# A change to a kernel

A Trainium2 kernel in raw Bass. Each change is traced through the code before it is run; then its result is given, and at the end why.

## The inputs

From the reference program:

~~~python
D_MODEL = 2048
BATCH = 1
SEQ = 256
DEPTH = 2
N_MIXERS = 4
HEAD_DIM = 128
GROUP_WIDTH = D_MODEL // N_MIXERS
MIX_WIDTH = N_MIXERS * GROUP_WIDTH
N_HEADS = GROUP_WIDTH // HEAD_DIM
Q_BLOCK = 128
ROPE_THETA = 10000.0
RMS_EPS = 1e-6
NEG_INF = -1e30
CMP_LEN = 32
CMP_STRIDE = 16
CMP_HIDDEN = HEAD_DIM
SEL_LEN = 64
SEL_TOPN = 16
WINDOW = 512
FORCED_BONUS = 1e6
MLA_Q_RANK = 384
MLA_KV_RANK = 128
MLA_NOPE = 128
MLA_ROPE = 64
MLA_V = 128
IN_WIDTH = sum(width for _, width in IN_SPLITS)
DEPTH_2 = 1
HEAD_DIM_2 = 64
A_HEADS = 8
A_WIDTH = A_HEADS * HEAD_DIM_2
DILATED_PAIRS = ((128, 1), (512, 4), (2048, 16))
B_WIDTH = 512
CONV_WIDTH = 31
C_Q_HEADS = 16
C_KV_HEADS = 2
C_WIDTH = C_Q_HEADS * HEAD_DIM_2
C_WINDOW = 128
MIX_WIDTH_2 = A_WIDTH + B_WIDTH + C_WIDTH
IN_WIDTHS = (A_WIDTH, A_WIDTH, A_WIDTH,
             B_WIDTH, B_WIDTH,
             C_WIDTH, C_KV_HEADS * HEAD_DIM_2, C_KV_HEADS * HEAD_DIM_2)
IN_WIDTH_2 = sum(IN_WIDTHS)
BLOCK = 128
EPS = 1e-6
def setup_inputs(seed=0):
    out = dict(first_inputs(seed))
    for name, value in second_inputs(seed + 1).items():
        if name != "x":
            out[name + "_2"] = value
    return out
def setup_inputs(seed=0):
    import zlib
    import numpy as np
    out = dict(_drawn_inputs(seed))
    spreads = {}
    factors = {'nsa_cmp_pos_k': 22.356,
     'nsa_cmp_pos_v': 6.719,
     'mla_q_norm_g': 8.0,
     'mla_kv_norm_g': 7.518,
     'norm1_g_2': 8.0,
     'a_q_g_2': 8.0,
     'a_k_g_2': 8.0,
     'conv_b_2': 25.149,
     'conv_ln_g_2': 45.393,
     'conv_ln_b_2': 43.131,
     'c_q_g_2': 8.0,
     'c_k_g_2': 8.0,
     'c_sinks_2': 149.316,
     'norm2_g_2': 6.082}
    for name, (base, spread) in spreads.items():
        noise = np.random.default_rng([zlib.crc32(name.encode()), seed]).standard_normal(out[name].shape)
        drawn = base * np.exp(spread * noise) if base else spread * noise
        out[name] = jnp.asarray(drawn.astype(out[name].dtype))
    for name, factor in factors.items():
        out[name] = (out[name] * factor).astype(out[name].dtype)
    return out
~~~

## The kernel

This version passes the check below. Parts that the changes do not touch are left out, as marked.

~~~python
from contextlib import ExitStack
import numpy as np
import concourse.bass as bass
from concourse import mybir
P = 128
F32 = mybir.dt.float32
F32R = mybir.dt.float32r
BF16 = mybir.dt.bfloat16
ALU = mybir.AluOpType
ACT = mybir.ActivationFunctionType
AX = mybir.AxisListType.X
LAYERS = 2
DM = 2048
T = 256
# ... lines 15 to 28 left out
GN = 512
RAW_SLOTS = 4
SPLIT_SLOTS = 4
SLOT_UNITS = 4
PARTS = 8
BLOCKS = 4
OPERAND_ALIGN = 2048
# ... lines 36 to 64 left out
FEATURE_PAIRS = {"sb_q": (0, 1), "sb_k": (0, 1), "fox_q": (1, 0), "fox_k": (1, 0)}
# ... lines 66 to 69 left out
class Unit:
    def __init__(self, weight, pieces, kts, layout, pair, operand, ktiles, first, last):
        self.weight, self.pieces, self.kts, self.layout = weight, pieces, kts, layout
        self.pair, self.operand, self.ktiles, self.first, self.last = pair, operand, ktiles, first, last
        self.n = sum(w for _, w in pieces)
# ... lines 75 to 80 stand in the diff
    def unit(name, pieces, g, layout, j):
        source, pieces = ("w_small", ((0, N_SMALL),)) if name == "nsa_win_small" else (weight, pieces)
        return Unit(source, pieces, (2 * j, 2 * j + 1), layout, g % 2, "x", KT, j == 0, j == KT // 2 - 1)
    def features_unit(c0, half, pair, j):
        return Unit(weight, ((c0 + half * GN // 2, GN // 2),), range(4 * j, 4 * j + 4), "f", pair, "x", KT,
                    j == 0, j == KT // 4 - 1)
    units = []
# ... lines 88 to 94 left out
def output_unit(weight, g, pair, last_pair, first_pair=0):
# ... lines 96 to 98 left out
    units = [Unit("cmp_w1", ((0, 4 * HD),), (2 * j, 2 * j + 1), "cmp", None, "cmp",
                  CMP_STRIDE, j == 0, j == CMP_STRIDE // 2 - 1) for j in range(CMP_STRIDE // 2)]
    for first, slot in zip((0, SLOT_UNITS), CMP_SLOTS):
        slots[slot] = [u for pair in zip(slots[slot], units[first:first + SLOT_UNITS]) for u in pair]
# ... lines 103 to 105 left out
    units = [output_unit("w_out", g, pair, 7) for g in range(DM // GN) for pair in range(8)]
    units[6].after_mid = NG * 2
    for unit in units[-SEAM_UNITS:]:
        unit.by_rows = True
    return slots_of(units)
def output_slots_2():
    def passed(g, *pairs, of):
        return [output_unit("w_out_2", g, pair, of[-1], of[0]) for pair in pairs]
    early, both = (4, 5, 6, 7), (4, 5, 6, 7, 0, 1)
    late, last = (0, 1, 2, 3), (2, 3)
    slots = [passed(0, 4, 5, of=early), passed(0, 6, of=early), passed(0, 7, of=early) + passed(1, 4, 5, 6, of=early),
             passed(1, 7, of=early), passed(2, 4, 5, 6, 7, of=both), passed(3, 4, of=both),
             passed(3, 5, 6, 7, of=both), passed(2, 0, 1, of=both), passed(3, 0, 1, of=both),
             passed(0, 0, 1, of=late), passed(1, 0, 1, of=late), passed(0, 2, 3, of=late),
             passed(1, 2, 3, of=late), passed(2, 2, 3, of=last), passed(3, 2, of=last), passed(3, 3, of=last)]
# ... lines 121 to 132 left out
SLOTS_2 = slots_of(input_units("w_in_2", GROUPS_2)) + output_slots_2()
NSLOT_2 = len(SLOTS_2)
UNITS_2 = sum(len(s) for s in SLOTS_2)
def unit_of_2(slot, n):
# ... lines 137 to 145 stand in the diff
    def page(size, *names):
        nonlocal off
        for n in names:
            at[n] = off
        off += size
# ... lines 151 to 160 left out
    off = -(-off // OPERAND_ALIGN) * OPERAND_ALIGN
# ... lines 162 to 212 left out
    off = common_end
# ... lines 214 to 239 left out
    at["conv_wT"] = at["xn2"] + 15 * kb
    off = common_end
    page(44 * kb, "ah")
    page(44 * kb, "al")
# ... lines 244 to 249 stand in the diff
    with ExitStack() as ctx:
        at, end = pages(-(-nc.sbuf_base // 64) * 64)
        assert end <= nc.sbuf_usable_end, (end, nc.sbuf_usable_end)
        def sb(name, shape, dt=F32, where=None):
            return nc.alloc_sbuf_tensor_at(name, shape, dt, offset=at[where or name])
        def sem(name):
            return ctx.enter_context(nc.semaphore(name))
        raw = sb("raw", [P, RAW_SLOTS, 2, GN])
        cmp_raw = sb("cmp_raw", [P, CMP_RAW_SLOTS, 2, GN], where="ml")
        wh = sb("wh", [P, SPLIT_SLOTS, 2, GN], F32R)
        wl = sb("wl", [P, SPLIT_SLOTS, 2, GN], F32R)
        x = sb("x", [P, TB, DM])
        xs = sb("xs", [P, 2, KT, T], F32R, where="xh")
        xh, xl = xs[:, 0, :, :], xs[:, 1, :, :]
# ... lines 264 to 325 left out
        o_mix = {"sb": sb("o_sb", [P, TB, 512]), "nsa": sb("o_nsa", [P, TB, 512]),
                 "fox": sb("o_fox", [P, TB, 512]), "mla": sb("o_mla", [P, TB, 512])}
# ... lines 328 to 352 left out
        conv_sq, conv_stat = sb("conv_sq", [P, 4, T]), sb("conv_stat", [P, TB, P])
        conv_ms = nc.alloc_sbuf_tensor_at("conv_ms", [P, 2, TB], F32, offset=at["conv_stat"] + TB * P * 4)
        conv_raw = sb("conv_raw", [P, 512])
# ... lines 356 to 361 stand in the diff
        st = psum[:, 4:8, :].rearrange("p b c -> p (b c)")
        all_banks = psum[:, :, :].rearrange("p b c -> p (b c)")
        raw_loaded = [sem(f"raw_loaded{i}") for i in range(RAW_SLOTS)]
        cmp_raw_loaded = [sem(f"cmp_raw_loaded{i}") for i in range(CMP_RAW_SLOTS)]
        hi_done = sem("hi_done")
        lo_done = sem("lo_done")
        unit_used = sem("unit_used")
        stage_done = sem("stage_done")
        act_mid_done = sem("act_mid_done")
        dve_mid_done = sem("dve_mid_done")
        named = {}
        def s(name):
            if name not in named:
                named[name] = sem(name)
            return named[name]
# ... lines 377 to 403 left out
        def rows(weight, l):
            if weight in ("w_in", "w_out", "w_small", "cmp_w1"):
                return d[weight][bass.ds(l, 1), :, :].rearrange("a k n -> (a k) n")
            return d[weight][0, :, :]
# ... lines 408 to 412 left out
        class Place:
            def __init__(self, units, slots, loads, once, single):
                self.units, self.slots, self.loads, self.once, self.single = units, slots, loads, once, single
        layer_units = [unit for slot in LAYER_SLOTS for unit in slot]
        ring_units = [n for n, unit in enumerate(layer_units) if unit.layout != "cmp"]
        ring_number = {n: k for k, n in enumerate(ring_units)}
# ... lines 419 to 430 left out
        def after(units, slots):
            return Place(LAYERS * LAYER_UNITS + units, LAYERS * NSLOT + slots,
                         [LAYERS * LAYER_LOADS_RING + units // RAW_SLOTS] * RAW_SLOTS, 1, True)
        def raw_buffer(place, n, unit):
            if unit.layout == "cmp":
# ... lines 436 to 442 stand in the diff
            eng.sem_inc(wait_passed[name], 1)
        def shaped(buffer, unit):
            return buffer.rearrange("p a (b c) -> p (a b) c", b=2) if unit.layout == "f" else buffer
        def load_unit(sp, place, n, unit, src):
            if unit.layout == "cmp":
                j = cmp_units.index(n)
                if j < CMP_RAW_SLOTS:
                    sp.wait_ge(unit_used, SPLIT_SLOTS + place.units)
                else:
                    sp.wait_ge(lo_done, RAW_SLOTS + place.units + cmp_units[j - CMP_RAW_SLOTS] + 1)
            else:
                k = n if place.single else ring_number[n]
                before = k - RAW_SLOTS if place.single or k < RAW_SLOTS else ring_units[k - RAW_SLOTS]
                sp.wait_ge(lo_done, RAW_SLOTS + place.units + before + 1)
            stand_alone(sp, "sp")
            buffer, loaded, _ = raw_buffer(place, n, unit)
            buffer = shaped(buffer, unit)
            (c0, w), = unit.pieces
            sp.dma_start(buffer[:, 0:len(unit.kts), 0:w], src(unit, c0, w)).then_inc(loaded, 16)
        def split_high(place, n, unit):
            act = nc.scalar
            buffer, loaded, count = raw_buffer(place, n, unit)
            act.wait_ge(loaded, count)
            act.wait_ge(unit_used, place.units + n + 1)
            k = len(unit.kts)
            act.activation(shaped(wh[:, n % SPLIT_SLOTS], unit)[:, 0:k, 0:unit.n],
                           shaped(buffer, unit)[:, 0:k, 0:unit.n], ACT.Copy).then_inc(hi_done, 1)
        def split_low(place, n, unit):
            dve = nc.vector
            dve.wait_ge(hi_done, place.units + n + 1)
            k = len(unit.kts)
            buffer, _, _ = raw_buffer(place, n, unit)
            dve.tensor_tensor(out=shaped(wl[:, n % SPLIT_SLOTS], unit)[:, 0:k, 0:unit.n],
                              in0=shaped(buffer, unit)[:, 0:k, 0:unit.n],
                              in1=shaped(wh[:, n % SPLIT_SLOTS], unit)[:, 0:k, 0:unit.n].bitcast(F32),
                              op=ALU.subtract).then_inc(lo_done, 1)
        def multiply(place, n, unit, operand=None, pieces=None):
            pe = nc.tensor
            if unit.after_mid is not None:
                pe.wait_ge(act_mid_done, place.slots + unit.after_mid + 2)
                pe.wait_ge(dve_mid_done, place.slots + unit.after_mid + 2)
            if unit.after is not None:
                pe.wait_ge(s(unit.after), 1)
            if pieces is None:
                pe.wait_ge(lo_done, RAW_SLOTS + place.units + n + 1)
            slot = n % SPLIT_SLOTS
            if unit.layout == "cmp":
                for kk, b in enumerate(unit.kts):
                    o, lhsT = psum[0:2 * CMP_ROWS, 7, :], cmpT[:, b, 0:2 * CMP_ROWS]
                    pe.matmul(o, lhsT, wh[:, slot, kk, :], start=unit.first and kk == 0, stop=False)
                    ins = pe.matmul(o, lhsT, wl[:, slot, kk, :], start=False, stop=unit.last and kk == 1)
                ins.then_inc(unit_used, 1)
                return
            ah_, al_ = operands[operand or unit.operand]
            out_ = acc[unit.pair]
            for kk, kt in enumerate(unit.kts):
                if pieces is not None:
                    pieces(kk)
                first = unit.first and kk == 0
                last = unit.last and kk == len(unit.kts) - 1
                hi_w, lo_w = (shaped(w[:, slot], unit)[:, kk, 0:unit.n] for w in (wh, wl))
                if unit.layout == "t":
                    for tb in range(TB):
                        tok = slice(tb * P, (tb + 1) * P)
                        o = out_[:, tb, 0:unit.n]
                        pe.matmul(o, ah_[:, kt, tok], hi_w, start=first, stop=False)
                        pe.matmul(o, ah_[:, kt, tok], lo_w, start=False, stop=False)
                        ins = pe.matmul(o, al_[:, kt, tok], hi_w, start=False, stop=last)
                else:
                    for j in range(2):
                        o, f = out_[:, j, :], slice(j * P, (j + 1) * P)
                        pe.matmul(o.rearrange("p (i t) -> p i t", i=2), hi_w[:, f], xs[:, :, kt, :], start=first,
                                  stop=False, skip_group_check=True)
                        ins = pe.matmul(o[:, 0:T], lo_w[:, f], xh[:, kt, :], start=False, stop=last,
                                        skip_group_check=True)
            ins.then_inc(unit_used, 1)
        def multiply_rows(place, n, unit, tb, between=None):
            ah_, al_ = operands[unit.operand]
            slot, tok, o = n % SPLIT_SLOTS, slice(tb * P, (tb + 1) * P), acc[unit.pair][:, tb, 0:unit.n]
            if tb == 0:
                nc.tensor.wait_ge(lo_done, RAW_SLOTS + place.units + n + 1)
            for kk, kt in enumerate(unit.kts):
                if kk and between is not None:
                    between()
                hi_w, lo_w = wh[:, slot, kk, 0:unit.n], wl[:, slot, kk, 0:unit.n]
# ... lines 528 to 532 left out
        def pe_last_rows(place, n, units, name, updates):
            for tb in range(TB):
                for j, unit in enumerate(units):
# ... lines 536 to 538 left out
                    if tb == 1:
                        ins.then_inc(unit_used, 1)
                if tb == 0:
                    ins.then_inc(s("first_rows"), 1)
        def pe_first_rows(place, name, updates, units):
# ... lines 544 to 547 left out
            for n, unit in enumerate(units):
                nc.tensor.wait_ge(s(name + "_operand"), rows_signal(place, 1, n))
                multiply_rows(place, n, unit, 1).then_inc(unit_used, 1)
            for _ in pe_turn_block(name, updates, 1):
                pass
        def pe_stage(place, h, stage):
            pe = nc.tensor
            pe.wait_ge(act_mid_done, place.slots + h + 1)
            pe.wait_ge(dve_mid_done, place.slots + h + 1)
            stand_alone(pe, "pe")
            if stage is nothing:
                pe.sem_inc(stage_done, 1)
            else:
                stage().then_inc(stage_done, 1)
        def act_mid(place, h, units, mid):
            act = nc.scalar
            act.wait_ge(unit_used, SPLIT_SLOTS + place.units + units)
            act.wait_ge(stage_done, place.slots + h + 2)
            stand_alone(act, "act")
            mid()
            act.drain().then_inc(act_mid_done, 1)
        def dve_mid(place, h, units, mid):
            dve = nc.vector
            dve.wait_ge(unit_used, SPLIT_SLOTS + place.units + units)
            dve.wait_ge(stage_done, place.slots + h + 2)
            stand_alone(dve, "dve")
            mid()
            dve.drain().then_inc(dve_mid_done, 1)
        def nothing():
# ... lines 577 to 669 left out
        def pool_rstd(count, name, parts, sums=sq_sums, rstd=rstd):
# ... lines 671 to 679 left out
            pool.tensor_tensor(out=rstd[:, lo_:hi_], in0=sums[:, lo_:hi_],
                               in1=minus_half.to_broadcast([P, hi_ - lo_]), op=ALU.pow).then_inc(s(name + "_rstd"), 1)
# ... lines 682 to 763 left out
        def act_operand(place, name, part, updates=0):
# ... lines 765 to 768 left out
        def dve_operand(place, name, part, updates=0):
# ... lines 770 to 777 left out
        def act_first(place, name, updates, scratch, units):
# ... lines 779 to 782 left out
            else:
                act = nc.scalar
                act.wait_ge(raw_first, 16)
                act.activation(wh[:, 0, 0, :], raw[:, 0, 0, :], ACT.Copy).then_inc(first_high, 1)
# ... lines 787 to 789 left out
                act.wait_ge(raw_loaded[0], 16)
                act.activation(wh[:, 0, 1, :], raw[:, 0, 1, :], ACT.Copy).then_inc(hi_done, 1)
# ... lines 792 to 807 left out
        def dve_first(place, name, updates, units, update, last_group):
# ... lines 809 to 813 left out
            if not updates:
# ... lines 815 to 823 left out
                dve.wait_ge(hi_done, 1)
                first_low_part(1).then_inc(lo_done, 1)
# ... lines 826 to 866 left out
        def pe_first_units(place, units):
# ... lines 868 to 872 left out
            def first(kk):
                if kk == 0:
                    pe.wait_ge(s("first_operand"), 1)
                else:
                    next(block_0)
                    pe.wait_ge(s("pre_operand"), 1)
                    pe.wait_ge(lo_done, RAW_SLOTS + 1)
            def second(kk):
                if kk == 0:
                    pe.wait_ge(s("pre_operand"), 2)
                    pe.wait_ge(lo_done, RAW_SLOTS + 2)
# ... lines 884 to 895 left out
        def act_mix_high(place, name, hi, kt0, bank):
            nc.scalar.activation(hi[:, kt0:kt0 + 4, :].rearrange("p k t -> p (k t)"),
                                 st[:, bank * 512:bank * 512 + 1024], ACT.Copy).then_inc(s(name + "_mix_high"), 1)
# ... lines 899 to 906 left out
        def ffn_place(i):
            a = after(UNITS_2, NSLOT_2)
            return Place(a.units + i * FFN_UNITS, a.slots + i * FFN_SLOTS,
# ... lines 910 to 923 stand in the diff
            def layer_src(l):
                return lambda unit, c0, w: weight_src(unit, l, c0, w)
            sp.dma_start(ident[:, :], d["c_ident"]).then_inc(ident_loaded, 16)
            def load_x(c0, c1, loaded):
                sp.dma_start(x[:, :, c0:c1], d["x"][0].rearrange("(b p) n -> p b n", p=P)[:, :, c0:c1])\
                    .then_inc(loaded, 16)
            def load_first():
                src = weight_src(LAYER_SLOTS[0][0], 0, *LAYER_SLOTS[0][0].pieces[0])
                load_x(0, 2 * P, x_first)
                sp.dma_start(raw[:, 0, 0:1, :], src[:, 0:1, :]).then_inc(raw_first, 16)
                sp.dma_start(raw[:, 0, 1:2, :], src[:, 1:2, :]).then_inc(raw_loaded[0], 16)
                load_x(2 * P, GN, x_loaded[0])
            for l in range(LAYERS):
                place = in_layer(l)
                for n in load_order():
# ... lines 939 to 944 left out
                    if l == 0 and n == PARTS - 1:
                        for dst, name in CONSTS[POOL_CONSTS:]:
                            sp.dma_start(dst, d[name]).then_inc(consts_loaded, 16)
            place, n = after(0, 0), 0
            for slot in SLOTS_2:
                for unit in slot:
                    load_unit(sp, place, n, unit, layer_src(0))
                    n += 1
            with sp.Fori(0, FFN_STEPS) as i:
                place = ffn_place(i)
# ... lines 955 to 967 stand in the diff
            sp.dma_start(out[P:T, 3 * GN:], x[:, 1, 3 * GN:]).then_inc(last_stored, 16)
            sp.wait_ge(out_stored, 16 * 3)
            sp.wait_ge(last_stored, 16 * 2)
        @block.gpsimd
        def _(pool):
            def load(dst, src, signal):
                pool.dma_start(dst, src, allow_slow_non_contiguous=True).then_inc(signal, 16)
# ... lines 975 to 978 left out
            for l in range(LAYERS):
                place = in_layer(l)
                def row(name):
# ... lines 982 to 984 left out
                pool.wait_ge(act_mid_done, place.slots + 1)
                pool.wait_ge(dve_mid_done, place.slots + 1)
                pool.wait_ge(stage_done, place.slots + 1)
                def load_bias(i):
                    off = 0
# ... lines 990 to 1011 left out
                for i in range(1, len(BIAS_GROUPS)):
                    pool.wait_ge(dve_mid_done, place.slots + 2 * BIAS_GROUPS[i - 1] + 3)
# ... lines 1014 to 1024 left out
            pool.wait_ge(act_mid_done, place.slots + 1)
            pool.wait_ge(dve_mid_done, place.slots + 1)
# ... lines 1027 to 1050 left out
            for i, g in ((0, 0), (0, 1), (1, 0)):
                pool.wait_ge(dve_mid_done, down_place(i).slots + g + 2)
# ... lines 1053 to 1055 left out
        def _(pe):
            pe.sem_inc(unit_used, SPLIT_SLOTS)
            pe.sem_inc(stage_done, 1)
            pe.wait_ge(ident_loaded, 16)
            for l in range(LAYERS):
# ... lines 1061 to 1232 left out
                def both(first, second):
# ... lines 1234 to 1283 left out
            def small_scores(qT, kT, first, mask):
                def place_product(parity, i, blk, start):
                    c = 2 * parity + i
                    half = slice(64 * parity, 64 * parity + 64)
                    c0, n = (c * T, T) if blk else (1024 + c * P, P)
# ... lines 1289 to 1318 left out
            def c_values(group):
                for kb in range(TB):
                    for parity in (0, 1):
                        o, c0 = value_rows(parity), (1024 + 2 * parity * P if kb else 2 * parity * T)
# ... lines 1323 to 1329 left out
            def a_values(first):
                for kb in range(TB):
                    for i in range(2):
                        for parity in (0, 1):
                            j, c = first + 2 * i + parity, 2 * parity + i
                            o, c0 = value_rows(parity)[:, i, :], (1024 + c * P if kb else c * T)
# ... lines 1336 to 1361 left out
            def both(first, second):
# ... lines 1363 to 1391 left out
            def turn_act():
                return pe_turn_mix(act_a, 0)
            def ffn_step(i, first):
                pl = ffn_place(i)
                for n, unit in enumerate(gate_up_units()):
# ... lines 1397 to 1403 left out
                    if n + 1 in FFN_SLOT_ENDS:
                        h = FFN_SLOT_ENDS.index(n + 1)
                        pe_stage(pl, h, turn_act if h == 0 and not first else nothing)
            ffn_step(0, True)
# ... lines 1408 to 1418 stand in the diff
                        pe.matmul(o, ah[:, kt, tok], hi_w, start=False, stop=False)
                        pe.matmul(o, ah[:, kt, tok], lo_w, start=False, stop=False)
                        ins = pe.matmul(o, al[:, kt, tok], hi_w, start=False, stop=unit.last)
                        if tb:
                            ins.then_inc(unit_used, 1)
                    if tb == 0:
# ... lines 1425 to 1442 stand in the diff
            after_unit, after_signal = {}, {}
            act.wait_ge(ident_loaded, 16)
            act.activation(hid_pos, ident[:, 0:2], ACT.Copy)
            class Splits:
                def __init__(self, place, slots):
                    self.place, self.units = place, [unit for slot in slots for unit in slot]
                    self.n = len(slots[0]) + len(slots[1])
                def next(self):
                    n, self.n = self.n, self.n + 1
                    split_high(self.place, n, self.units[n])
                    after_unit.get(n, nothing)()
# ... lines 1454 to 1466 left out
            for l in range(LAYERS):
                place = in_layer(l)
                act_first(place, "pre", l, xn, LAYER_SLOTS[0] + LAYER_SLOTS[1])
                def latent_squares():
                    act.wait_ge(layer_loads, 16 * LAYER_LOADS * place.once)
                    act.activation(w_uq_hi[:, :, :].rearrange("p t n -> p (t n)"),
                                   w_uq[:, :, :].rearrange("p t n -> p (t n)"), ACT.Copy).then_inc(s("mla_high"), 1)
# ... lines 1474 to 1485 left out
                def latent_values_high():
                    act.activation(w_ukv_hi[:, :], w_ukv[:, :], ACT.Copy).then_inc(s("mla_high"), 1)
# ... lines 1488 to 1497 left out
                def hidden_silu():
                    both = st[:, 1536:1536 + 32].rearrange("p (i c) -> p i c", i=2)
# ... lines 1500 to 1551 left out
                def high(name, kt0):
# ... lines 1553 to 1592 left out
            def softmax(name, sink=False, divide=True):
# ... lines 1594 to 1599 left out
                act.wait_ge(s(name + "_factor"), 1)
                for blk, base, n in ((0, 1024, P), (1, 0, T)):
                    for h in range(4):
                        part = prob2[:, base + h * n:base + (h + 1) * n]
# ... lines 1604 to 1610 stand in the diff
            def conv_gate_sigmoid():
                for tb in range(TB):
                    ins = act.activation(tmp2[:, tb, :], acc[1][:, tb, :], ACT.Sigmoid, scale=x_rstd[:, tb:tb + 1])
                ins.then_inc(s("b_gate2"), 1)
# ... lines 1615 to 1626 left out
            def conv_high():
                act.activation(mh2[:, 4:8, :], conv_sq[:, :, :], ACT.Copy).then_inc(s("conv_high2"), 1)
# ... lines 1629 to 1648 left out
            slots_with_mids(splits, SLOTS_2, {
                0: lambda: (act.activation(ident_r[:, :], ident[:, :], ACT.Copy), act.wait_ge(block2_loads, 16 * BLOCK2_LOADS),
                            act.activation(count_hi[:, :], log_count[:, :], ACT.Copy).then_inc(s("count_hi2"), 1)),
# ... lines 1652 to 1681 left out
            def ffn_step(i, first):
                pl = ffn_place(i)
                for n, unit in enumerate(units):
# ... lines 1685 to 1693 left out
                    elif n == 7:
                        act_mid(pl, 0, FFN_SLOT_ENDS[0], nothing if first else lambda: act_turned(i))
                    elif n == 11:
                        act_mid(pl, 1, FFN_SLOT_ENDS[1], gate_part)
# ... lines 1698 to 1716 stand in the diff
                return dve.tensor_tensor(out=out_, in0=in0, in1=in1, op=op)
            def flat(t):
                return t.rearrange("p a b -> p (a b)")
            dve.sem_inc(lo_done, RAW_SLOTS)
            dve.sem_inc(dve_mid_done, 1)
# ... lines 1722 to 1750 left out
            class Splits:
                def __init__(self, place, slots):
                    self.place, self.units = place, [unit for slot in slots for unit in slot]
                    self.n = len(slots[0]) + len(slots[1])
                def next(self):
                    n, self.n = self.n, self.n + 1
                    split_low(self.place, n, self.units[n])
                    after_unit.get(n, nothing)()
# ... lines 1759 to 1772 left out
            for l in range(LAYERS):
# ... lines 1774 to 1783 left out
                def features(name, dst, half):
                    pair, part = FEATURE_PAIRS[name][half], dst[:, 2 * half:2 * half + 2, :]
# ... lines 1786 to 1949 left out
                def low(name, kt0):
# ... lines 1951 to 1983 left out
                    14: lambda: (dve.tensor_copy(flat(o_mix["sb"][:, :, :]), st[:, 0:1024]),
                                 dve_scaled_out(o_mix["mla"], st[:, 1024:2048]),
                                 scaled_features("fox_q", fox_qT, 8, 0)),
# ... lines 1987 to 2058 left out
            def sinks_sum(name, divide=False):
# ... lines 2060 to 2070 left out
                tt(p1, p1, bc(factor[:, 4:8], T), ALU.mult)
                tt(p0, p0, bc(factor[:, 0:4], P), ALU.mult)
            def factors(name):
                dve.reciprocal(factor, den)
# ... lines 2075 to 2081 stand in the diff
            def dve_taps(n):
                dve.wait_ge(s("conv_h2"), 1)
                conv_taps(done[0], done[0] + n)
                done[0] += n
# ... lines 2086 to 2092 left out
            def conv_mean_square():
                dve.tensor_scalar(out=conv_ms[:, 0, :], in0=st[:, 1536:1536 + TB], scalar1=1.0 / 512, scalar2=EPS,
                                  op0=ALU.mult, op1=ALU.add).then_inc(s("conv_ms2"), 1)
# ... lines 2096 to 2116 left out
            def last_output():
                tt(x[:, :, 3 * GN:], acc[1], x[:, :, 3 * GN:], ALU.add).then_inc(x_ready, 1)
# ... lines 2119 to 2142 left out
                11: lambda: (sinks_max("c10", 8), head_sums("aq2", 512), mid_taps(11), sinks_sum("c10", True)),
                12: lambda: head_scale("aq2", 1, 512, split_heads(aqn)),
                13: lambda: (sinks_max("c14", 12), head_sums("ak2", 512), out_low("c10", 12), mid_taps(13),
                             sinks_sum("c14", True)),
                14: lambda: head_scale("ak2", 0, 512, split_heads(akn)),
                15: lambda: out_low("c14", 14),
                17: lambda: (softmax_max("a0"), mid_taps(17), softmax_sum("a0")),
                18: lambda: add_output(0),
                19: lambda: (softmax_max("a4"), out_low("a0", 0), add_output(1), mid_taps(19), softmax_sum("a4")),
# ... lines 2152 to 2175 left out
            def ffn_step(i, first):
                pl = ffn_place(i)
# ... lines 2178 to 2187 left out
                        dve_mid(pl, 1, FFN_SLOT_ENDS[1], nothing)
            ffn_step(0, True)
            with dve.Fori(1, FFN_STEPS) as i:
                ffn_step(i, False)
# ... lines 2192 to 2214 stand in the diff
    def rope(pos, half):
        inv = (np.float32(10000.0) ** (-np.arange(half, dtype=np.float32) / np.float32(half))).astype(np.float32)
        ang = pos.astype(np.float32)[:, None] * inv[None, :]
# ... lines 2218 to 2234 left out
    for low in (0, CMP_ROWS):
# ... lines 2236 to 2274 left out
~~~

## The check

Each version is built for the chip and then run in the instruction-level simulator with its race detector on. The run must end, and the outputs must be finite and agree with the reference within bounds. A version can fail by a data race, a semaphore race, a deadlock, NaN or inf, wrong values, a read of memory that it has not written, or a refusal by the build. The simulator fills memory that was never written with NaN and refuses most reads of bytes that still belong to an earlier tile. The race detector takes semaphore waits and drains, with what follows from them, as order. Queue order serves between TensorE's matmuls and transposes, except in the row-tile case below; on another engine it does not order a compute instruction's write after an earlier compute instruction's read, whatever the distance. It also counts as data races, when nothing orders them, two engines on one PSUM bank and 32-partition quadrant, reads included; two matmuls from different row tiles of one tiling mode into one bank and quadrant; and two Pool instructions in which different Q7 cores both read or both write the same 16 partitions, the cores being counted from each operand's start partition. A wait on an engine's compute instruction covers its earlier compute instructions. Most reads of SBUF or PSUM bytes last written under another tensor's name are refused, padding included.

## Change 1, to the kernel above

~~~diff
--- before.py
+++ after.py
@@ -75,6 +75,7 @@
         self.after_mid = None
         self.after = None
         self.by_rows = False
+        self.raw = self.part = None
 def slots_of(units):
     return [units[i:i + SLOT_UNITS] for i in range(0, len(units), SLOT_UNITS)]
 def input_units(weight, groups):
@@ -137,9 +138,55 @@
     return sum(len(s) for s in SLOTS_2[:slot]) + n
 FFN_STEPS = DFF // GN
 FFN_KT = DFF // P
-DOWN_KTS = [(2 * j, 2 * j + 1) for j in range(20)] + [(40 + j,) for j in range(4)]
-DOWN_UNITS = len(DOWN_KTS)
+SEVEN_PAIRS = (4, 7, 10, 13, 16, 19)
+SEVEN_BATCH = 3
+DOWN_MIDDLE = "CCCSCCSCCSCCSCCSCS"
+EIGHT_FIRST = 2
 LAST_ROWS = 4
+class DownPlan:
+    def __init__(self):
+        self.units, self.raws, self.released = [], [], []
+        eights = [pair for pair in range(20) if pair not in SEVEN_PAIRS]
+        first, middle = eights[:EIGHT_FIRST], iter(eights[EIGHT_FIRST:])
+        sevens = iter(range(len(SEVEN_PAIRS)))
+        for g in range(2):
+            for pair in first:
+                self.eight(g, (2 * pair, 2 * pair + 1), pair == first[0], False)
+        for kind in DOWN_MIDDLE:
+            if kind == "S":
+                self.seven(next(sevens))
+            else:
+                pair = next(middle)
+                for g in range(2):
+                    self.eight(g, (2 * pair, 2 * pair + 1), False, False)
+        self.last_seven_end = max(n for n, unit in enumerate(self.units) if unit.part is not None) + 1
+        self.halves_end = []
+        for g in range(2):
+            for j in range(LAST_ROWS):
+                self.eight(g, (40 + j,), False, j == LAST_ROWS - 1)
+            self.halves_end.append(len(self.units))
+        assert self.last_seven_end == len(self.units) - 2 * LAST_ROWS
+        assert len(self.units) % SPLIT_SLOTS == 0 and len(self.raws) % RAW_SLOTS == 0
+    def load(self, g, kts, released):
+        self.raws.append((g, kts))
+        self.released.append(released)
+        return len(self.raws) - 1
+    def eight(self, g, kts, first, last):
+        unit = Unit("w_down_2", ((0, GN),), kts, "t", g, "act", FFN_KT, first, last)
+        unit.raw = self.load(g, kts, len(self.units))
+        self.units.append(unit)
+    def seven(self, j):
+        pair, n = SEVEN_PAIRS[j], len(self.units)
+        kts = (2 * pair, 2 * pair + 1)
+        raws = [self.load(0, kts, n + 2), self.load(1, kts, n + 1)]
+        assert raws[0] % 2 == 0
+        for part, raw in enumerate((raws[0], raws[1], raws[0], None)):
+            unit = Unit("w_down_2", ((0, GN),), kts, "s", j, "act", FFN_KT, j == 0, j == len(SEVEN_PAIRS) - 1)
+            unit.part, unit.raw = part, raw
+            self.units.append(unit)
+DOWN = DownPlan()
+DOWN_UNITS = len(DOWN.units)
+SECOND_SUMS = 25
 def pages(base):
     kb = 1024
     at, off = {}, base
@@ -244,6 +291,11 @@
     at["xn3"] = at["al"]
     page(4 * kb, "silu")
     page(4 * kb, "act")
+    at["raw_more"] = at["raw"] - 2 * kb
+    at["sum_high"], at["sum_low"] = at["xh"], at["xh"] + 12 * kb
+    at["act_whole"] = at["mix_one"] = off
+    at["mix_two"] = off + 2 * kb
+    page(6 * kb, "act_whole_end")
     ffn_end = off
     return at, max(layers_end, block2_end, ffn_end)
 def build(nc, d, out):
@@ -356,6 +408,12 @@
         ah, al = sb("ah", [P, FFN_KT, T], F32R), sb("al", [P, FFN_KT, T], F32R)
         xn3 = sb("xn3", [P, DM])
         silu, act_a = sb("silu", [P, TB, 512]), sb("act", [P, TB, 512])
+        raw_more = sb("raw_more", [P, 1 + 2 * RAW_SLOTS, GN])
+        n_sevens = len(SEVEN_PAIRS)
+        sum_high, sum_low = sb("sum_high", [P, n_sevens, 4, P], F32R), sb("sum_low", [P, n_sevens, 4, P], F32R)
+        sums = sb("sums", [P, n_sevens, 4, P], where="sum_low")
+        act_whole = sb("act_whole", [P, SEVEN_BATCH, 2, T])
+        mix_one, mix_two = sb("mix_one", [P, GN]), sb("mix_two", [P, GN])
         psum = ctx.enter_context(nc.psum_tensor("psum", [P, 8, 512], F32))
         acc = [psum[:, 0:2, :], psum[:, 2:4, :]]
         accf = [a.rearrange("p b c -> p (b c)") for a in acc]
@@ -436,7 +494,7 @@
                 j = cmp_units.index(n)
                 loads = (place.once - 1) * (len(cmp_units) // CMP_RAW_SLOTS) + j // CMP_RAW_SLOTS + 1
                 return cmp_raw[:, j % CMP_RAW_SLOTS], cmp_raw_loaded[j % CMP_RAW_SLOTS], 16 * loads
-            k = n if place.single else ring_number[n]
+            k = unit.raw if unit.raw is not None else n if place.single else ring_number[n]
             return raw[:, k % RAW_SLOTS], raw_loaded[k % RAW_SLOTS], 16 * (place.loads[k % RAW_SLOTS] + k // RAW_SLOTS + 1)
         wait_passed = {name: sem(f"{name}_wait_passed") for name in ("sp", "pe", "act", "dve", "pool")}
         def stand_alone(eng, name):
@@ -910,14 +968,64 @@
                          [q + i * (FFN_UNITS // RAW_SLOTS) for q in a.loads], 1, True)
         def down_place(i):
             a = after(UNITS_2 + FFN_STEPS * FFN_UNITS, NSLOT_2 + FFN_STEPS * FFN_SLOTS + 1)
-            return Place(a.units + i * 2 * DOWN_UNITS, a.slots + i * 2,
-                         [q + i * (2 * DOWN_UNITS // RAW_SLOTS) for q in a.loads], 1, True)
+            return Place(a.units + i * DOWN_UNITS, a.slots + i * 2,
+                         [q + i * (len(DOWN.raws) // RAW_SLOTS) for q in a.loads], 1, True)
         def gate_up_units():
             return [Unit(w, ((0, GN),), (2 * j, 2 * j + 1), "t", i, "x", KT, j == 0, j == KT // 2 - 1)
                     for i, w in enumerate(("w_gate_2", "w_up_2")) for j in range(KT // 2)]
-        def down_units(g):
-            return [Unit("w_down_2", ((0, GN),), kts, "t", g, "act", FFN_KT, j == 0, j == 23)
-                    for j, kts in enumerate(DOWN_KTS)]
+        def seven_number(i, unit):
+            return i * n_sevens + unit.pair
+        def seven_operands(unit):
+            a, b = unit.kts
+            hi, lo = slice(0, P), slice(P, T)
+            def of_sum(which):
+                return sum_high[:, unit.pair, which, :], sum_low[:, unit.pair, which, :]
+            return (((ah[:, a, hi], al[:, a, hi], 4), (ah[:, b, hi], al[:, b, hi], 0)),
+                    (of_sum(2) + (6,), of_sum(3) + (2,)),
+                    (of_sum(0) + (7,), (ah[:, b, lo], al[:, b, lo], 1)),
+                    (of_sum(1) + (5,),))[unit.part]
+        def multiply_seven(place, n, unit):
+            pe = nc.tensor
+            pe.wait_ge(lo_done, RAW_SLOTS + place.units + n + 1)
+            for k, (x_hi, x_lo, bank) in enumerate(seven_operands(unit)):
+                o, hi_w, lo_w = psum[:, bank, :], wh[:, n % SPLIT_SLOTS, k, :], wl[:, n % SPLIT_SLOTS, k, :]
+                first, last = unit.first and bank >= 4, unit.last and bank >= 4
+                pe.matmul(o, x_hi, hi_w, start=first, stop=False)
+                pe.matmul(o, x_hi, lo_w, start=False, stop=False)
+                ins = pe.matmul(o, x_lo, hi_w, start=False, stop=last)
+            ins.then_inc(unit_used, 1)
+        def seven_high(place, i, n, unit):
+            act = nc.scalar
+            if unit.part == 0:
+                return split_high(place, n, unit)
+            act.wait_ge(s("weight_sums"), 2 * seven_number(i, unit) + (2 if unit.part == 2 else 1))
+            if unit.part < 3:
+                return split_high(place, n, unit)
+            act.wait_ge(unit_used, place.units + n + 1)
+            act.activation(wh[:, n % SPLIT_SLOTS, 0, :], raw_more[:, 0, :], ACT.Copy).then_inc(hi_done, 1)
+        def seven_low(place, i, n, unit):
+            dve = nc.vector
+            if unit.part == 3:
+                dve.wait_ge(hi_done, place.units + n + 1)
+                dve.tensor_tensor(out=wl[:, n % SPLIT_SLOTS, 0, :], in0=raw_more[:, 0, :],
+                                  in1=wh[:, n % SPLIT_SLOTS, 0, :].bitcast(F32), op=ALU.subtract).then_inc(lo_done, 1)
+                return
+            split_low(place, n, unit)
+            if unit.part:
+                return
+            k = unit.raw
+            b11, b21, b12, b22 = (1 + 2 * (k % RAW_SLOTS) + j for j in range(4))
+            dve.wait_ge(raw_loaded[k % RAW_SLOTS + 1], 16 * (place.loads[k % RAW_SLOTS + 1] + k // RAW_SLOTS + 1))
+            dve.drain()
+            dve.tensor_tensor(out=raw_more[:, b11, :], in0=raw_more[:, b12, :], in1=raw_more[:, b11, :], op=ALU.subtract)
+            dve.drain()
+            dve.tensor_tensor(out=raw_more[:, 0:b12 + 1:b12, :],
+                              in0=raw_more[:, b22, :].unsqueeze(1).to_broadcast([P, 2, GN]),
+                              in1=raw_more[:, b11:b12 + 1:2, :], op=ALU.subtract)
+            dve.drain().then_inc(s("weight_sums"), 1)
+            dve.tensor_tensor(out=raw_more[:, b21, :], in0=raw_more[:, b21, :], in1=raw_more[:, 0, :],
+                              op=ALU.subtract)
+            dve.drain().then_inc(s("weight_sums"), 1)
         block = ctx.enter_context(nc.Block())
         @block.sync
         def _(sp):
@@ -955,13 +1063,15 @@
                 for n, unit in enumerate(gate_up_units()):
                     load_unit(sp, place, n, unit, lambda unit, c0, w: rows(unit.weight, 0).rearrange(
                         "(t p) n -> p t n", p=P)[:, unit.kts[0]:unit.kts[-1] + 1, bass.ds(i * GN, GN)])
-            with sp.Fori(0, 2) as i:
+            down_rows = d["w_down_2"][0, :, :].rearrange("(t p) n -> p t n", p=P)
+            for i in range(2):
                 place = down_place(i)
-                for g in range(2):
-                    for j, unit in enumerate(down_units(g)):
-                        load_unit(sp, place, g * DOWN_UNITS + j, unit, lambda unit, c0, w: rows(unit.weight, 0).rearrange(
-                            "(t p) n -> p t n", p=P)[:, unit.kts[0]:unit.kts[-1] + 1,
-                                                     bass.ds(i * (2 * GN) + g * GN, GN)])
+                for k, (g, kts) in enumerate(DOWN.raws):
+                    before = k - RAW_SLOTS if k < RAW_SLOTS else DOWN.released[k - RAW_SLOTS]
+                    sp.wait_ge(lo_done, RAW_SLOTS + place.units + before + 1)
+                    sp.dma_start(raw[:, k % RAW_SLOTS, 0:len(kts), :],
+                                 down_rows[:, kts[0]:kts[-1] + 1, (2 * i + g) * GN:(2 * i + g + 1) * GN])\
+                        .then_inc(raw_loaded[k % RAW_SLOTS], 16)
             sp.wait_ge(s("last_rows_ready"), 1)
             sp.dma_start(out[0:P, 3 * GN:], x[:, 0, 3 * GN:]).then_inc(last_stored, 16)
             sp.wait_ge(dve_mid_done, down_place(1).slots + 3)
@@ -1408,11 +1518,11 @@
             with pe.Fori(1, FFN_STEPS) as i:
                 ffn_step(i, False)
             def down_last(pl):
-                units = list(enumerate(down_units(1)))[DOWN_UNITS - LAST_ROWS:]
+                units = list(enumerate(DOWN.units))[DOWN_UNITS - LAST_ROWS:]
                 for tb in range(TB):
                     tok = slice(tb * P, (tb + 1) * P)
-                    for j, unit in units:
-                        n, (kt,) = DOWN_UNITS + j, unit.kts
+                    for n, unit in units:
+                        (kt,) = unit.kts
                         o, hi_w, lo_w = acc[1][:, tb, :], wh[:, n % SPLIT_SLOTS, 0, :], wl[:, n % SPLIT_SLOTS, 0, :]
                         if tb == 0:
                             pe.wait_ge(lo_done, RAW_SLOTS + pl.units + n + 1)
@@ -1425,18 +1535,28 @@
                         ins.then_inc(s("last_first_rows"), 1)
             for i in range(2):
                 pl = down_place(i)
-                for g in range(2):
-                    last_rows = LAST_ROWS if i == 1 and g == 1 else 0
-                    for j, unit in enumerate(down_units(g)[:DOWN_UNITS - last_rows]):
-                        if i == 0 and g == 0 and unit.kts[0] == FFN_KT - 4:
-                            pe.wait_ge(act_mid_done, down_place(0).slots + 1)
-                            pe.wait_ge(dve_mid_done, down_place(0).slots + 1)
-                        multiply(pl, g * DOWN_UNITS + j, unit)
-                        if i == 0 and g == 0 and j == SLOT_UNITS - 1:
-                            pe_stage(ffn_place(FFN_STEPS), 0, turn_act)
-                    if last_rows:
-                        down_last(pl)
-                    pe_stage(pl, g, nothing)
+                for n, unit in enumerate(DOWN.units[:DOWN_UNITS - LAST_ROWS * i]):
+                    if n == EIGHT_FIRST:
+                        pe.wait_ge(dve_mid_done, (ffn_place(FFN_STEPS) if i == 0 else pl).slots + 1)
+                    if unit.part is None:
+                        multiply(pl, n, unit)
+                    else:
+                        if unit.part == 0:
+                            if i == 0 and unit.pair == 0:
+                                pe.wait_ge(act_mid_done, down_place(0).slots + 1)
+                                pe.wait_ge(dve_mid_done, down_place(0).slots + 1)
+                            if i == 0 and unit.pair % SEVEN_BATCH == 0:
+                                pe.wait_ge(s("sums_low"), unit.pair // SEVEN_BATCH + 1)
+                            if i == 1 and unit.pair == 0:
+                                pe.wait_ge(s("sevens_added"), 1)
+                        multiply_seven(pl, n, unit)
+                    if i == 0 and n == SLOT_UNITS - 1:
+                        pe_stage(ffn_place(FFN_STEPS), 0, turn_act)
+                    if n + 1 == DOWN.halves_end[0]:
+                        pe_stage(pl, 0, nothing)
+                if i == 1:
+                    down_last(pl)
+                pe_stage(pl, 1, nothing)
         @block.scalar
         def _(act):
             act.sem_inc(act_mid_done, 1)
@@ -1604,7 +1724,7 @@
                         act.activation(part, part, ACT.Copy, scale=factor[:, blk * 4 + h:blk * 4 + h + 1])
             def out_high(name, kt0):
                 act.activation(mh2[:, kt0:kt0 + 2, :].rearrange("p k t -> p (k t)"), st[:, 1536:2048], ACT.Copy)\
-                    .then_inc(s(name + "_out_high"), 1)
+                    .then_inc(s("out_high2"), 1)
             def a_values_scaled():
                 for tb in range(TB):
                     act.activation(av[:, tb, :], acc[1][:, tb, :], ACT.Copy, scale=x_rstd[:, tb:tb + 1])
@@ -1698,19 +1818,29 @@
             ffn_step(0, True)
             with act.Fori(1, FFN_STEPS) as i:
                 ffn_step(i, False)
+            def sums_high(batch):
+                part = slice(batch * SEVEN_BATCH, (batch + 1) * SEVEN_BATCH)
+                act.wait_ge(s("sums_formed"), batch + 1)
+                act.activation(sum_high[:, part, :, :], sums[:, part, :, :], ACT.Copy).then_inc(s("sums_high"), 1)
             for i in range(2):
                 pl = down_place(i)
-                for n, unit in enumerate(down_units(0) + down_units(1)):
-                    split_high(pl, n, unit)
+                for n, unit in enumerate(DOWN.units):
+                    if unit.part is None:
+                        split_high(pl, n, unit)
+                    else:
+                        seven_high(pl, i, n, unit)
                     if i == 0 and n == SLOT_UNITS - 1:
                         act_mid(ffn_place(FFN_STEPS), -1, 0, nothing)
                     elif i == 0 and n == 2 * SLOT_UNITS - 1:
                         act_mid(ffn_place(FFN_STEPS), 0, SLOT_UNITS, lambda: act_turned(FFN_STEPS))
+                        sums_high(0)
+                    elif i == 0 and n == SECOND_SUMS:
+                        sums_high(1)
                     elif n == SLOT_UNITS - 1:
                         act_mid(pl, -1, 0, nothing)
-                    elif n == DOWN_UNITS + SLOT_UNITS - 1:
-                        act_mid(pl, 0, DOWN_UNITS, nothing)
-            act_mid(down_place(1), 1, 2 * DOWN_UNITS, nothing)
+                    elif n == DOWN_UNITS - 1:
+                        act_mid(pl, 0, DOWN.halves_end[0], nothing)
+            act_mid(down_place(1), 1, DOWN_UNITS, nothing)
         @block.vector
         def _(dve):
             def tt(out_, in0, in1, op):
@@ -2075,7 +2205,7 @@
                 dve.drain().then_inc(s(name + "_factor"), 1)
                 splits.next()
             def out_low(name, kt0):
-                dve.wait_ge(s(name + "_out_high"), 1)
+                dve.wait_ge(s("out_high2"), ("c00", "c04", "c10", "c14", "a0", "a4").index(name) + 1)
                 tt(ml2[:, kt0:kt0 + 2, :].rearrange("p k t -> p (k t)"), st[:, 1536:2048],
                    mh2[:, kt0:kt0 + 2, :].rearrange("p k t -> p (k t)").bitcast(F32), ALU.subtract)
             done = [0]
@@ -2192,23 +2322,78 @@
             def down_out(i, g):
                 part = slice((2 * i + g) * GN, (2 * i + g + 1) * GN)
                 tt(x[:, :, part], acc[g], x[:, :, part], ALU.add)
+            def form_sums(batch):
+                first, part = SEVEN_PAIRS[batch * SEVEN_BATCH], slice(batch * SEVEN_BATCH, (batch + 1) * SEVEN_BATCH)
+                step = SEVEN_PAIRS[1] - SEVEN_PAIRS[0]
+                chosen = slice(first, first + step * (SEVEN_BATCH - 1) + 1, step)
+                high, low = (a.rearrange("p (k two) t -> p k two t", two=2)[:, chosen, :, :].bitcast(F32)
+                             for a in (ah[:, :, :], al[:, :, :]))
+                tt(act_whole[:, :, :, :], high, low, ALU.add)
+                dve.drain()
+                a11, a21 = act_whole[:, :, 0, 0:P], act_whole[:, :, 0, P:T]
+                a12, a22 = act_whole[:, :, 1, 0:P], act_whole[:, :, 1, P:T]
+                tt(sums[:, part, 0, :], a21, a22, ALU.add)
+                tt(sums[:, part, 2, :], a11, a21, ALU.subtract)
+                dve.drain()
+                tt(sums[:, part, 1, :], sums[:, part, 0, :], a11, ALU.subtract)
+                dve.drain()
+                tt(sums[:, part, 3, :], a12, sums[:, part, 1, :], ALU.subtract)
+                dve.drain().then_inc(s("sums_formed"), 1)
+            def sums_rest(batch):
+                part = slice(batch * SEVEN_BATCH, (batch + 1) * SEVEN_BATCH)
+                dve.wait_ge(s("sums_high"), batch + 1)
+                tt(sum_low[:, part, :, :], sums[:, part, :, :], sum_high[:, part, :, :].bitcast(F32), ALU.subtract)\
+                    .then_inc(s("sums_low"), 1)
+            def add_sevens(i, piece):
+                left, right = (slice((2 * i + g) * GN, (2 * i + g + 1) * GN) for g in range(2))
+                both = slice(left.start, right.stop)
+                if piece == 0:
+                    dve.tensor_copy(out=mix_one[:, :], in_=psum[:, 4, :])
+                    dve.drain()
+                    tt(x[:, 0, left], mix_one[:, :], x[:, 0, left], ALU.add)
+                    tt(mix_two[:, :], psum[:, 5, :], mix_one[:, :], ALU.add)
+                    dve.drain()
+                elif piece == 1:
+                    tt(x[:, 0, right], mix_two[:, :], x[:, 0, right], ALU.add)
+                    tt(mix_one[:, :], psum[:, 6, :], mix_two[:, :], ALU.add)
+                    dve.drain()
+                elif piece == 2:
+                    row = x[:, 1, both].rearrange("p (g n) -> p g n", g=2)
+                    tt(row, mix_one[:, :].unsqueeze(1).to_broadcast([P, 2, GN]), row, ALU.add)
+                    dve.drain()
+                else:
+                    tt(x[:, :, right], psum[:, 7, :].unsqueeze(1).to_broadcast([P, 2, GN]), x[:, :, right], ALU.add)
+                    dve.drain().then_inc(s("sevens_added"), 1)
             for i in range(2):
                 pl = down_place(i)
-                for n, unit in enumerate(down_units(0) + down_units(1)):
-                    split_low(pl, n, unit)
+                for n, unit in enumerate(DOWN.units):
+                    if unit.part is None:
+                        split_low(pl, n, unit)
+                    else:
+                        seven_low(pl, i, n, unit)
                     if i == 0 and n == SLOT_UNITS - 1:
                         dve_mid(ffn_place(FFN_STEPS), -1, 0, up_part)
+                        form_sums(0)
                     elif i == 0 and n == 2 * SLOT_UNITS - 1:
                         dve_mid(ffn_place(FFN_STEPS), 0, SLOT_UNITS, lambda: act_low(FFN_STEPS))
+                        sums_rest(0)
+                    elif i == 0 and n == SECOND_SUMS - SLOT_UNITS:
+                        form_sums(1)
+                    elif i == 0 and n == SECOND_SUMS:
+                        sums_rest(1)
                     elif n == SLOT_UNITS - 1:
                         dve_mid(pl, -1, 0, lambda: down_out(0, 1))
-                    elif n == DOWN_UNITS + SLOT_UNITS - 1:
-                        dve_mid(pl, 0, DOWN_UNITS, lambda: down_out(i, 0))
+                    if DOWN.halves_end[0] <= n + 1 < DOWN_UNITS:
+                        if n + 1 == DOWN.halves_end[0]:
+                            dve.wait_ge(unit_used, SPLIT_SLOTS + pl.units + DOWN.last_seven_end)
+                        add_sevens(i, n + 1 - DOWN.halves_end[0])
+                    if n == DOWN_UNITS - 1:
+                        dve_mid(pl, 0, DOWN.halves_end[0], lambda: down_out(i, 0))
             def last_out(tb):
                 return tt(x[:, tb, 3 * GN:], acc[1][:, tb, :], x[:, tb, 3 * GN:], ALU.add)
             dve.wait_ge(s("last_first_rows"), 1)
             last_out(0).then_inc(s("last_rows_ready"), 1)
-            dve_mid(down_place(1), 1, 2 * DOWN_UNITS, lambda: last_out(1))
+            dve_mid(down_place(1), 1, DOWN_UNITS, lambda: last_out(1))
 def constants():
     bf16 = mybir.dt.np(BF16)
     i, j = np.arange(P)[:, None], np.arange(P)[None, :]
~~~

### Trace

1. Hunks in order.
- `Unit` gains `raw`, `part`.
- `DownPlan` replaces `DOWN_KTS`; `SECOND_SUMS = 25`.
- `pages`: `raw_more` at `raw` − 2 KiB, `sum_high`/`sum_low` on `xh`, `act_whole`/`mix_one`/`mix_two` on a new 6 KiB page.
- New tensors; `sums` shares bytes with `sum_low`, `raw_more` overlays `raw`.
- `raw_buffer` uses `unit.raw`.
- `down_place`, `seven_operands`, `multiply_seven` (banks 0, 1, 2, 4 to 7), `seven_high`, `seven_low`; semaphore `weight_sums`.
- SP down loads unrolled, waits by `DOWN.released`.
- PE `down_last` and down loop; waits on `sums_low`, `sevens_added`.
- ACT `out_high` increments a shared `out_high2`; `sums_high`.
- DVE `out_low` waits by index; `form_sums`, `sums_rest`, `add_sevens`.

2. Plan counts. There are 14 eight-pairs: 2 first, and 12 for the 12 C letters; 6 S letters. Units: 4 + 24 + 24 + 8 = 60. Raws: 4 + 24 + 12 + 8 = 48. Sevens start at n = 10, 18, 26, 34, 42, 48, with raws (10,11), (16,17), (22,23), (28,29), (34,35), (38,39), all even first. `last_seven_end` = 52 = 60 − 8, `halves_end` = [56, 60]. The asserts hold.

3. Addresses. `raw` is [P, 4, 2, 512] fp32, 16 KiB. `raw_more` has 9 rows of 2 KiB from `raw` − 2 KiB, so row 1 + 2·slot + j is `raw[:, slot, j]`. Seven 0 has k = 10, slot 2: b11 = 5, b21 = 6, b12 = 7, b22 = 8. Rows 5 and 6 are slot 2 (g = 0), rows 7 and 8 slot 3 (g = 1). Row 0 lies below `raw`; the page order that says what lives there, or whether it lies above `sbuf_base`, is left out. `sum_high` and `sum_low` are 6·4·128·4 = 12 KiB each, 24 KiB inside the 32 KiB of `xs`.

4. Who wrote rows 5 to 8, and under which name? The load is `sp.dma_start(raw[:, k % RAW_SLOTS, 0:len(kts), :], ...)`, written under the tensor `raw`. `raw_more` is a separate allocation, `sb("raw_more", [P, 1 + 2 * RAW_SLOTS, GN])`. At i = 0, n = 10, `seven_low` runs `tensor_tensor(out=raw_more[:, b11, :], in0=raw_more[:, b12, :], in1=raw_more[:, b11, :])`. Rows 7 and 5 were last written by the DMAs of raws 11 and 10, as `raw`. No printed line writes them as `raw_more` first. The check refuses most reads of bytes last written under another tensor's name. This read is reached on every schedule: fault G.

5. An earlier read of the same kind? `form_sums` writes `sums`, declared `where="sum_low"`, and reads `sums`. ACT `sums_high` reads `sums` and writes `sum_high`. `sums_rest` reads `sums` and `sum_high` and writes `sum_low` in place; PE then reads `sum_low`, last written as `sum_low`. Batch 1 uses part 3:6, other bytes. `act_whole` is written before it is read; `mix_one` and `mix_two` are written before read in `add_sevens`. These names are consistent. A second mismatch follows step 4: part 1's `split_high` reads `raw[:, 3]`, whose row 7 was just written as `raw_more` by `out=raw_more[:, 0:b12 + 1:b12, :]`.

6. Is overwriting `xh` ordered? `form_sums(0)` follows `dve_mid(ffn_place(FFN_STEPS), -1, 0, up_part)`, which waits `unit_used` ≥ SPLIT_SLOTS + all FFN units, so PE's reads of `xs` are complete. ACT writes `sum_high` after `sums_formed`, which inherits that order. Batch 0 reads kts 8, 9, 14, 15, 20, 21, from FFN steps 2, 3, 5. Batch 1 reads kts 26, 27, 32, 33, 38, 39; step 9 supplies 36 to 39, and `form_sums(1)` at n = 21 comes after `act_low(FFN_STEPS)` at n = 7. The 6 KiB `act_whole` page lies beyond the FFN pages but may overlap layer pages long finished; the size total cannot be formed.

7. Deadlock in the first slots? `ffn_place(FFN_STEPS).slots` is S, `down_place(0).slots` is S + 1. PE at n = 2 waits `dve_mid_done` ≥ S + 1, given by DVE's mid after `split_low(3)`. That mid needs `unit_used` for earlier units only, and `split_low(3)` needs ACT's `unit_used` ≥ units + 4, met by the offset of 4 without any down unit. PE at n = 10 waits mids ≥ S + 2 (done at n = 7) and `sums_low` ≥ 1 (`sums_rest(0)` at n = 7 after ACT's `sums_high(0)`). Pair 3 at n = 34 needs `sums_low` ≥ 2, given at n = 25. No cycle there.

8. Ring release around sevens. Raw 14 reuses slot 2 and waits `lo_done` for `released[10]` = unit 12; raw 15 waits for unit 11. Units 14 and 15 use raws 12 and 13, released by units 8 and 9. DVE's wait for slot 3: 16·(loads + 10//4 + 1), the same count `raw_buffer` gives raw 11 (11//4 = 2). Raw 11 waits on unit 7, so it arrives. Row 0 is rewritten by the next seven on DVE after its wait on `hi_done`, which covers ACT's earlier part-3 read.

9. `weight_sums`. Two increments per seven: 1 after rows 0 and b12, 2 after b21. Part 1 waits 2s + 1, part 2 waits 2s + 2, part 3 waits 2s + 1. Both come from DVE drains in order. DVE's overwrite of b11 follows `split_low`'s wait on `hi_done`, so ACT's read is done, and a drain separates DVE's own read.

10. Arithmetic. T1 = B12 − B11 in b11, T2 = B22 − T1 in row 0, T3 = B22 − B12 in b12. The broadcast instruction reads rows 5 and 7 and writes 0 and 7, each element read before or as it is written. b21 becomes B21 − T2. Banks: 4 = A11·B11, 0 += A12·B21, 6 = S3·T3, 2 += S4·B22, 7 = S1·T1, 1 += A22·(B21 − T2), 5 = S2·T2. C11 gets bank 4, C12 gets 4+5+7, C21 gets 4+5+6, C22 gets 4+5+6+7: the Winograd form. `acc[1][:, 0]` is bank 2 and `acc[0][:, 1]` bank 1, as required.

11. PSUM. Banks 4 to 7 start at seven 0 after `turn_act`'s readers finish (mids ≥ S + 2). `add_sevens` waits `unit_used` for 52 units; PE then touches only banks 0 to 3. At i = 1, `sevens_added` ≥ 1 guards the restart. Each `tt` has at most one PSUM input, which the Trainium skill, page "PSUM — Partial Sum Buffer", gives as the limit for VectorE. `down_out` follows a drain after piece 3.

12. `out_high2`. All increments come from ACT in queue order; the calls that fix the order c00, c04, c10, c14, a0, a4 are largely left out. The printed DVE order c10 (13), c14 (15), a0 (19) agrees with the index list.

13. Weighing. Counts, waits and arithmetic close. The read at step 4 of `raw_more` rows 7 and 5, last written by DMA as `raw`, is certain at i = 0, n = 10. The unseen bytes below `raw` and the space total could bring an earlier refusal but rest on omitted lines. The forecast is a refused read of bytes under another tensor's name.

Verdict before the run: it reads memory that it has not written, or goes out of bounds (chance of passing: 10 in 100).

### Result

The version read memory that it had not written, or went out of bounds.

~~~text
RuntimeError: Attempt to read data for sbuf tensor raw_more_169 (id: 126) accessed memory that's potentially conflicting with
  - raw_49 (line 306, 
~~~

## Trying a fix

Step 4 found this fault: `raw_more_169` is the allocation whose rows 7 and 5 the first seven reads, and `raw_49` is the name its loads wrote. Step 5's reverse mismatch in `split_high` is the same slip. The message is cut after "line 306,". Ring rows need one name.

~~~diff
--- before.py
+++ after.py
@@ -409,5 +409,6 @@
         xn3 = sb("xn3", [P, DM])
         silu, act_a = sb("silu", [P, TB, 512]), sb("act", [P, TB, 512])
-        raw_more = sb("raw_more", [P, 1 + 2 * RAW_SLOTS, GN])
+        raw_more = sb("raw_more", [P, 1, GN])
+        raw_rows = raw[:, :, :, :].rearrange("p a b n -> p (a b) n")
         n_sevens = len(SEVEN_PAIRS)
         sum_high, sum_low = sb("sum_high", [P, n_sevens, 4, P], F32R), sb("sum_low", [P, n_sevens, 4, P], F32R)
@@ -1015,14 +1016,13 @@
                 return
             k = unit.raw
-            b11, b21, b12, b22 = (1 + 2 * (k % RAW_SLOTS) + j for j in range(4))
+            b11, b21, b12, b22 = (2 * (k % RAW_SLOTS) + j for j in range(4))
             dve.wait_ge(raw_loaded[k % RAW_SLOTS + 1], 16 * (place.loads[k % RAW_SLOTS + 1] + k // RAW_SLOTS + 1))
             dve.drain()
-            dve.tensor_tensor(out=raw_more[:, b11, :], in0=raw_more[:, b12, :], in1=raw_more[:, b11, :], op=ALU.subtract)
+            dve.tensor_tensor(out=raw_rows[:, b11, :], in0=raw_rows[:, b12, :], in1=raw_rows[:, b11, :], op=ALU.subtract)
             dve.drain()
-            dve.tensor_tensor(out=raw_more[:, 0:b12 + 1:b12, :],
-                              in0=raw_more[:, b22, :].unsqueeze(1).to_broadcast([P, 2, GN]),
-                              in1=raw_more[:, b11:b12 + 1:2, :], op=ALU.subtract)
+            dve.tensor_tensor(out=raw_more[:, 0, :], in0=raw_rows[:, b22, :], in1=raw_rows[:, b11, :], op=ALU.subtract)
+            dve.tensor_tensor(out=raw_rows[:, b12, :], in0=raw_rows[:, b22, :], in1=raw_rows[:, b12, :], op=ALU.subtract)
             dve.drain().then_inc(s("weight_sums"), 1)
-            dve.tensor_tensor(out=raw_more[:, b21, :], in0=raw_more[:, b21, :], in1=raw_more[:, 0, :],
+            dve.tensor_tensor(out=raw_rows[:, b21, :], in0=raw_rows[:, b21, :], in1=raw_more[:, 0, :],
                               op=ALU.subtract)
             dve.drain().then_inc(s("weight_sums"), 1)
~~~

Loads, splits and in-place differences now all use `raw`; only the row below it is `raw_more`, written before it is read. The strided write becomes two writes of disjoint rows, both covered by the drain that raises `weight_sums`. No bytes or semaphores are added. The risk that remains is what the left-out pages keep below `raw`, and any later fault that the refused read at the first seven hid. Chance of passing: 77 in 100.

The patched version passed the check.

The run confirms that one name for the ring rows ends the refusal; the patched version was not run on a chip. The addresses, the waits and the values are the same as before, so the patch only settles the naming and quiets the check. It gives up one part of the change: the strided subtraction that wrote row 0 and `b12` together is now two VectorE instructions in each seven. What lies below `raw` is still left out.

## Why change 1 failed

The rule comes from the check: most reads of bytes last written under another tensor's name are refused. Before the change, the down loads and both of their splits reached these bytes through `raw_buffer`, as `raw`.

By the code, only the checker objects: VectorE reads slot 3 after its own `raw_loaded` wait for the full count, and slot 2 after `hi_done`, which follows ScalarE's wait on that load. The Trainium skill, page "DMA: Bandwidth & Descriptors", says that the full increment means the data has landed. A chip was not run.

The trace in hindsight. The forecast was right, and step 4 decided it. Step 5's second mismatch goes with the same patch, since `b12` is now written as `raw`. Steps 3, 6 and 12 rested on left-out lines: the bytes below `raw`, the space total, the FFN step behind each kt, and the call order for `out_high2`. The failing version built and reached the simulator, which settles the space doubt. The patched version leaves those lines unchanged and passes, which settles the others in the simulator only.

To carry over. When a change adds a tensor at an offset that overlaps an existing one, find the name under which each byte was last written before its first read under the new name. Where data written under one name has to be read under the other, as with `raw` and `raw_more` here, one cure is to reach those bytes through one tensor, directly or by a view of it. An overlap such as `sums` and `sum_low` is allowed, since each name reads only what was last written under it.
